# Feed-forward hidden dimension retiled from 128 to 126 rows per tile, with the down-projection block order and the weight packing rewritten to match

A Trainium2 kernel in Tile, reviewed for correctness before it was run.

## The reference

~~~python
import jax, jax.numpy as jnp
from jax import lax
import numpy as np
D_MODEL = 2048
BATCH = 1
SEQ = 256
DEPTH = 1
DEC_BATCH = 8
DEC_SEQ = 8
PAST_LEN = 2048
PAGE_SIZE = 128
D_MIX = D_MODEL
D_A = D_MIX // 2
A_HEADS = 8
A_EXPAND = 128
A_VDIM = D_A // A_HEADS
FORGET_DIM = A_HEADS * A_EXPAND
C_CONV = D_MIX - D_A
CONV_W = 31
CHUNK = 64
D_FF = 5632
MEM_LEN = 256
XA_HEADS = 4
XA_HDIM = 128
XA_DIM = XA_HEADS * XA_HDIM
D_IN = 2 * FORGET_DIM + 2 * D_A + 2 * C_CONV
EPS = 1e-6
FFN_RES = 0.5
kernel_name = 'hymba_hgrn2_conformer_macaron_step'
def rmsnorm(x, g):
    xf = x.astype(jnp.float32)
    y = xf * lax.rsqrt(jnp.mean(xf * xf, axis=-1, keepdims=True) + EPS)
    return (y * g.astype(jnp.float32)).astype(x.dtype)
def swiglu_ffn(x, wg, wu, wd):
    return (jax.nn.silu(x @ wg) * (x @ wu)) @ wd
def hgrn2_recurrence(q, k, logf, v, s0):
    N, L, H, E = q.shape
    DV = v.shape[-1]
    C = CHUNK if L % CHUNK == 0 else L
    nc = L // C
    def to_chunks(a):
        return a.reshape(N, nc, C, H, a.shape[-1]).transpose(1, 0, 3, 2, 4)
    causal = jnp.tril(jnp.ones((C, C), dtype=bool))[None, None, :, :, None]
    def step(S, inp):
        qc, kc, fc, vc = inp
        b = jnp.cumsum(fc, axis=2)
        decay = jnp.exp(jnp.where(causal, b[:, :, :, None, :] - b[:, :, None, :, :], -jnp.inf))
        A = jnp.einsum('nhte,nhtse,nhse->nhts', qc, decay, kc)
        o = jnp.einsum('nhts,nhsd->nhtd', A, vc) + jnp.einsum('nhte,nhed->nhtd', qc * jnp.exp(b), S)
        b_end = b[:, :, -1, :]
        k_to_end = kc * jnp.exp(b_end[:, :, None, :] - b)
        S = jnp.exp(b_end)[..., None] * S + jnp.einsum('nhse,nhsd->nhed', k_to_end, vc)
        return S, o
    S, o = lax.scan(step, s0, (to_chunks(q), to_chunks(k), to_chunks(logf), to_chunks(v)))
    o = o.transpose(1, 0, 3, 2, 4).reshape(N, L, H, DV)
    return o, S
def mixer(h, s0, buf0, lb, w_in, gnorm, conv_w, conv_b, ln_g, ln_b, w_out):
    N, L, _ = h.shape
    f32 = jnp.float32
    z = h @ w_in
    idx = [FORGET_DIM, 2 * FORGET_DIM, 2 * FORGET_DIM + D_A, 2 * FORGET_DIM + 2 * D_A,
           2 * FORGET_DIM + 2 * D_A + C_CONV]
    zq, zf, zi, zg, za, zb = jnp.split(z, idx, axis=-1)
    q = jax.nn.silu(zq.astype(f32)).reshape(N, L, A_HEADS, A_EXPAND)
    f = lb + (1.0 - lb) * jax.nn.sigmoid(zf.astype(f32))
    logf = jnp.log(f).reshape(N, L, A_HEADS, A_EXPAND)
    k = (1.0 - f).reshape(N, L, A_HEADS, A_EXPAND)
    v = zi.astype(f32).reshape(N, L, A_HEADS, A_VDIM)
    o, s_new = hgrn2_recurrence(q, k, logf, v, s0.astype(f32))
    o = rmsnorm(o, gnorm) * jax.nn.silu(zg.astype(f32).reshape(N, L, A_HEADS, A_VDIM))
    o_a = o.reshape(N, L, D_A)
    u = za.astype(f32) * jax.nn.sigmoid(zb.astype(f32))
    ucat = jnp.concatenate([buf0.astype(f32), u], axis=1)
    buf_new = ucat[:, ucat.shape[1] - (CONV_W - 1):]
    dw = lax.conv_general_dilated(ucat, conv_w.astype(f32)[:, None, :], (1,), 'VALID',
                                  dimension_numbers=('NWC', 'WIO', 'NWC'),
                                  feature_group_count=C_CONV) + conv_b.astype(f32)
    mu = jnp.mean(dw, axis=-1, keepdims=True)
    var = jnp.mean(jnp.square(dw - mu), axis=-1, keepdims=True)
    ln = (dw - mu) * lax.rsqrt(var + EPS) * ln_g.astype(f32) + ln_b.astype(f32)
    o_b = jax.nn.silu(ln)
    out = jnp.concatenate([o_a, o_b], axis=-1).astype(h.dtype) @ w_out
    return out, s_new.astype(s0.dtype), buf_new.astype(buf0.dtype)
def mem_kv(mem, g, wk, wv):
    N, M, _ = mem.shape
    mn = rmsnorm(mem, g)
    return (mn @ wk).reshape(N, M, XA_HEADS, XA_HDIM), (mn @ wv).reshape(N, M, XA_HEADS, XA_HDIM)
def cross_attn(h, mk, mv, wq, wo):
    N, L, _ = h.shape
    q = (h @ wq).reshape(N, L, XA_HEADS, XA_HDIM)
    s = jnp.einsum('nlhd,nmhd->nhlm', q.astype(jnp.float32), mk.astype(jnp.float32)) * (XA_HDIM ** -0.5)
    p = jax.nn.softmax(s, axis=-1)
    o = jnp.einsum('nhlm,nmhd->nlhd', p, mv.astype(jnp.float32)).reshape(N, L, XA_DIM)
    return o.astype(h.dtype) @ wo
def block(x, mk, mv, s0, buf0, lb, p):
    (n_f1, f1_g, f1_u, f1_d, n_mix, w_in, gnorm, conv_w, conv_b, ln_g, ln_b, w_out,
     n_xa, xa_q, xa_o, n_f2, f2_g, f2_u, f2_d) = p
    x = x + FFN_RES * swiglu_ffn(rmsnorm(x, n_f1), f1_g, f1_u, f1_d)
    m, s_new, buf_new = mixer(rmsnorm(x, n_mix), s0, buf0, lb, w_in, gnorm, conv_w, conv_b, ln_g, ln_b, w_out)
    x = x + m
    x = x + cross_attn(rmsnorm(x, n_xa), mk, mv, xa_q, xa_o)
    x = x + FFN_RES * swiglu_ffn(rmsnorm(x, n_f2), f2_g, f2_u, f2_d)
    return x, s_new, buf_new
def setup_inputs(seed: int = 0) -> dict:
    key = jax.random.key(seed)
    ks = iter(jax.random.split(key, 48))
    def nrm(shape, scale):
        return scale * jax.random.normal(next(ks), shape, jnp.float32)
    def gain(shape):
        return 1.0 + nrm(shape, 0.05)
    return {
        'x_prompt': nrm((BATCH, SEQ, D_MODEL), 1.0),
        'x_sample': nrm((DEC_BATCH, DEC_SEQ, D_MODEL), 1.0),
        'mem_prompt': nrm((BATCH, MEM_LEN, D_MODEL), 1.0),
        'state_hgrn': nrm((DEPTH, DEC_BATCH, A_HEADS, A_EXPAND, A_VDIM), 0.1),
        'state_conv': nrm((DEPTH, DEC_BATCH, CONV_W - 1, C_CONV), 0.5),
        'cache_mem_k': nrm((DEPTH, DEC_BATCH, MEM_LEN, XA_HEADS, XA_HDIM), 1.0),
        'cache_mem_v': nrm((DEPTH, DEC_BATCH, MEM_LEN, XA_HEADS, XA_HDIM), 1.0),
        'norm_ffn1': gain((DEPTH, D_MODEL)),
        'ffn1_w_gate': nrm((DEPTH, D_MODEL, D_FF), D_MODEL ** -0.5),
        'ffn1_w_up': nrm((DEPTH, D_MODEL, D_FF), D_MODEL ** -0.5),
        'ffn1_w_down': nrm((DEPTH, D_FF, D_MODEL), D_FF ** -0.5),
        'norm_mix': gain((DEPTH, D_MODEL)),
        'w_in': nrm((DEPTH, D_MODEL, D_IN), D_MODEL ** -0.5),
        'hgrn_lb': nrm((DEPTH + 1, FORGET_DIM), 0.5),
        'hgrn_gnorm': gain((DEPTH, A_VDIM)),
        'conv_w': nrm((DEPTH, CONV_W, C_CONV), CONV_W ** -0.5),
        'conv_b': nrm((DEPTH, C_CONV), 0.02),
        'conv_ln_g': gain((DEPTH, C_CONV)),
        'conv_ln_b': nrm((DEPTH, C_CONV), 0.02),
        'w_out': nrm((DEPTH, D_MIX, D_MODEL), D_MIX ** -0.5),
        'norm_xattn': gain((DEPTH, D_MODEL)),
        'norm_mem': gain((DEPTH, D_MODEL)),
        'xattn_wq': nrm((DEPTH, D_MODEL, XA_DIM), D_MODEL ** -0.5),
        'xattn_wk': nrm((DEPTH, D_MODEL, XA_DIM), D_MODEL ** -0.5),
        'xattn_wv': nrm((DEPTH, D_MODEL, XA_DIM), D_MODEL ** -0.5),
        'xattn_wo': nrm((DEPTH, XA_DIM, D_MODEL), XA_DIM ** -0.5),
        'norm_ffn2': gain((DEPTH, D_MODEL)),
        'ffn2_w_gate': nrm((DEPTH, D_MODEL, D_FF), D_MODEL ** -0.5),
        'ffn2_w_up': nrm((DEPTH, D_MODEL, D_FF), D_MODEL ** -0.5),
        'ffn2_w_down': nrm((DEPTH, D_FF, D_MODEL), D_FF ** -0.5),
        'norm_final': gain((D_MODEL,)),
    }
def reference(x_prompt, x_sample, mem_prompt, state_hgrn, state_conv, cache_mem_k, cache_mem_v,
              norm_ffn1, ffn1_w_gate, ffn1_w_up, ffn1_w_down,
              norm_mix, w_in, hgrn_lb, hgrn_gnorm, conv_w, conv_b, conv_ln_g, conv_ln_b, w_out,
              norm_xattn, norm_mem, xattn_wq, xattn_wk, xattn_wv, xattn_wo,
              norm_ffn2, ffn2_w_gate, ffn2_w_up, ffn2_w_down, norm_final):
    lb_all = jnp.cumsum(jax.nn.softmax(hgrn_lb.astype(jnp.float32), axis=0), axis=0)
    B = x_prompt.shape[0]
    xp, xs = x_prompt, x_sample
    sh_p, sc_p, mk_p, mv_p, sh_s, sc_s = [], [], [], [], [], []
    for l in range(DEPTH):
        p = (norm_ffn1[l], ffn1_w_gate[l], ffn1_w_up[l], ffn1_w_down[l],
             norm_mix[l], w_in[l], hgrn_gnorm[l], conv_w[l], conv_b[l], conv_ln_g[l], conv_ln_b[l], w_out[l],
             norm_xattn[l], xattn_wq[l], xattn_wo[l],
             norm_ffn2[l], ffn2_w_gate[l], ffn2_w_up[l], ffn2_w_down[l])
        lb = lb_all[l]
        mk, mv = mem_kv(mem_prompt, norm_mem[l], xattn_wk[l], xattn_wv[l])
        s0 = jnp.zeros((B, A_HEADS, A_EXPAND, A_VDIM), state_hgrn.dtype)
        b0 = jnp.zeros((B, CONV_W - 1, C_CONV), state_conv.dtype)
        xp, s_new, b_new = block(xp, mk, mv, s0, b0, lb, p)
        sh_p.append(s_new); sc_p.append(b_new); mk_p.append(mk.astype(cache_mem_k.dtype)); mv_p.append(mv.astype(cache_mem_v.dtype))
        xs, s_new, b_new = block(xs, cache_mem_k[l], cache_mem_v[l], state_hgrn[l], state_conv[l], lb, p)
        sh_s.append(s_new); sc_s.append(b_new)
    y_prompt = rmsnorm(xp, norm_final)
    y_sample = rmsnorm(xs, norm_final)
    return (y_prompt, y_sample, jnp.stack(sh_p), jnp.stack(sc_p), jnp.stack(mk_p), jnp.stack(mv_p),
            jnp.stack(sh_s), jnp.stack(sc_s))
_drawn_inputs = setup_inputs
def setup_inputs(seed=0):
    import zlib
    import numpy as np
    out = dict(_drawn_inputs(seed))
    spreads = {}
    factors = {'hgrn_gnorm': 3.158,
     'conv_b': 3.677,
     'conv_ln_b': 7.799,
     'norm_xattn': 8.0,
     'norm_ffn2': 3.359}
    for name, (base, spread) in spreads.items():
        noise = np.random.default_rng([zlib.crc32(name.encode()), seed]).standard_normal(out[name].shape)
        drawn = base * np.exp(spread * noise) if base else spread * noise
        out[name] = __import__('jax').numpy.asarray(drawn.astype(out[name].dtype))
    for name, factor in factors.items():
        out[name] = (out[name] * factor).astype(out[name].dtype)
    return out
~~~

## The kernel before

This version passed the check below.

Parts that the change does not touch are left out, as marked.

~~~python
import contextlib
import dataclasses
import numpy as np
import concourse.bacc as bacc
import concourse.bass as bass
import concourse.tile as tile
from concourse import bass_utils, mybir
F32 = mybir.dt.float32
F32R = mybir.dt.float32r
U8 = mybir.dt.uint8
AF = mybir.ActivationFunctionType
ALU = mybir.AluOpType
AX = mybir.AxisListType
P = 128
DM = 2048
KT = DM // P
FF = 5632
FT = FF // P
NP = 256
NS = 64
T = NP + NS
NSEQ = 8
TS = 8
NH = 8
NC = 8
TAPS = 31
PAD = TAPS - 1
USEQ = PAD + TS
UW = PAD + NP + NSEQ * USEQ
XH = 4
MEM = 256
XCUTS = ((0, 1), (1, 2), (2, 4), (4, 6), (6, 8), (8, 12), (12, 16))
HEAD = 5
EPS = 1e-6
PARTS = [8, 8, 8, 8, 8, 4]
LEVELS = [(0, T), (1, T), (2, T), (4, T), (8, NP), (16, NP), (32, NP)]
V_NORM = {"ffn1": 0, "mix": 16, "xattn": 32, "mem": 48, "ffn2": 64, "final": 80}
V_LB = 96
V_GN = 112
V_CB = 113
V_LG = 121
V_LBIAS = 129
V_CW = 137
V_TOT = V_CW + TAPS * NC
G_TOT = 2 * 3 * FT + 8 + 48 + 16 + 4 + 4
CRATE = 1.5
HRATE = 1.15
OUTPARTS = [list(range(7)), list(range(8, 16)) + [7]]
def out_order():
    for part, tiles in enumerate(OUTPARTS):
        behind = 0 if part else 3
        order = [(n, kt) for n in range(behind) for kt in tiles[:-1]] + [(n, tiles[-1]) for n in range(behind)]
        order += [(n, kt) for n in range(behind, KT) for kt in tiles]
        for n, kt in order:
            yield n, kt, kt == tiles[0], kt == tiles[-1], part
def mixer_order():
    convs = [("c", i) for i in range(NC)]
    heads = [("h", i) for i in range(NH)]
    return convs[:1] + [p for pair in zip(convs[1:], heads) for p in pair] + heads[-1:]
def restride(ap, offset, dims):
    base = ap.ap
    return dataclasses.replace(ap, offset=ap.offset + offset, ap=[list(base[0])] + [list(d) for d in dims])
def hymba(tc, A, O):
    nc = tc.nc
    count = [0]
    def tl(pool, shape, dt, tag, bufs):
        count[0] += 1
        return pool.tile(shape, dt, tag=tag, name=f"{tag}_{count[0]}", bufs=bufs)
    def after(ins, first):
        tc.add_manual_dep(
            ins.ins,
            first.ins.name,
            mybir.DependencyInfo(mybir.DependencyClass.NoSync, mybir.DependencyReason.DATA),
            reason="accumulation",
        )
    with (
        tc.tile_pool(name="const", bufs=1) as cp,
        tc.tile_pool(name="main", bufs=1) as mp,
        tc.tile_pool(name="psum", bufs=1, space=bass.MemoryType.PSUM) as pp,
    ):
        def phase(name):
            return tc.tile_pool(name=name, bufs=1, reuse_waits="tile")
        def acc():
            return tl(pp, [P, 512], F32, "acc", 4)
        def sm():
            return tl(pp, [P, 512], F32, "sm", 4)
        vec = cp.tile([P, V_TOT], F32, name="vec")
        x0 = cp.tile([P, KT + T], F32, name="x0")
        xparts = [x0[:, KT:].unsqueeze(1)]
        for k0, k1 in XCUTS[1:]:
            xparts.append(cp.tile([P, k1 - k0, T], F32, name=f"x{k0}"))
        xs = [xp[:, k - k0, :] for (k0, k1), xp in zip(XCUTS, xparts) for k in range(k0, k1)]
        ones = cp.tile([P, P], F32, name="ones")
        ident = cp.tile([P, P], F32, name="ident")
        eps = cp.tile([P, 1], F32, name="eps")
        msk = cp.tile([P, len(LEVELS), T], U8, name="msk")
        vmask = cp.tile([P, 2], F32, name="vmask")
        sel = cp.tile([P, NS], F32, name="sel")
        at = [cp.tile([P, T], F32, name=f"at{i}") for i in range(2)]
        lb = cp.tile([P, NH], F32, name="lb")
        oml = cp.tile([P, NH], F32, name="oml")
        noml = cp.tile([P, NH], F32, name="noml")
        kT = cp.tile([P, XH, MEM], F32, name="kT")
        vM = cp.tile([P, 2, 512], F32, name="vM")
        rmem = cp.tile([P, MEM], F32, name="rmem")
        def norm(name, k):
            c = V_NORM[name] + k
            return vec[:, c : c + 1]
        def split(hi, lo, src):
            nc.scalar.copy(hi, src)
            nc.vector.tensor_tensor(lo, src, hi.bitcast(F32), ALU.subtract)
        def pair(tag, w=T):
            return (tl(mp, [P, w], F32R, tag + "h", 16), tl(mp, [P, w], F32R, tag + "l", 17 if tag == "h" else 16))
        fetched = [0]
        units = []
        upos = [0]
        ahead = [4]
        def load(cuts=(0, 1024)):
# ... lines 119 to 122 left out
            fetched[0] += 1
            return raw
        def halves():
            units.append((tl(mp, [P, 1024], F32R, "whi", 4), tl(mp, [P, 1024], F32R, "wlo", 4)))
            return units[-1]
        early = []
        def fetch():
            with tc.high_priority():
                raw = early.pop(0) if early else load()
                split(*halves(), raw)
        def unit():
            while len(units) < 2 * G_TOT and len(units) < upos[0] + ahead[0]:
                fetch()
            u = units[upos[0]]
            units[upos[0]] = None
            upos[0] += 1
            return u
        queues = []
        def pump():
            for q in queues:
                q["due"] = q.get("due", 0) + q["rate"]
                while q["due"] >= 1:
                    q["due"] -= 1
                    while q["jobs"]:
                        try:
                            with tc.high_priority() if q.get("first") else contextlib.nullcontext():
                                next(q["jobs"][0])
                            break
                        except StopIteration:
                            q["jobs"].pop(0)
        def drain():
            while any(q["jobs"] for q in queues):
                pump()
            queues.clear()
        mms = [0]
        pace = [4]
        def tick(n):
            mms[0] += n
            if mms[0] >= pace[0]:
                mms[0] -= pace[0]
                pump()
        def mm3(out, w, kk, xh, xl, first, last):
            hi = w[0][:, kk * P : (kk + 1) * P]
            lo = w[1][:, kk * P : (kk + 1) * P]
            nc.tensor.matmul(out, hi, xh, start=first, stop=False)
            nc.tensor.matmul(out, hi, xl, start=False, stop=False)
            nc.tensor.matmul(out, lo, xh, start=False, stop=last)
            tick(1)
        def strip(xg, ps, between=None):
            for half in range(2):
                if half and between is not None:
                    between()
                w = unit()
                for kk in range(8):
                    k = half * 8 + kk
                    mm3(ps, w, kk, *xg[k], k == 0, k == KT - 1)
        def root(r, ps, n):
            v = tl(mp, [P, r.shape[-1]], F32, "sq", 2)
            a = sm()[:, : r.shape[-1]]
            nc.scalar.activation(r, ps, AF.Sqrt, bias=eps, scale=1.0 / n)
            nc.scalar.activation(v, ps, AF.Identity, bias=eps, scale=1.0 / n)
            nc.vector.reciprocal(r, r)
            nc.scalar.activation(a, r, AF.Square)
            nc.vector.scalar_tensor_tensor(a, v, -0.5, a, ALU.mult, ALU.mult)
            nc.vector.scalar_tensor_tensor(r, a, 1.5, r, ALU.add, ALU.mult)
        class Stat:
            def __init__(self, tail=False):
                self.n = 0
                self.tail = tail
            def add(self, x):
                if self.n == 0:
                    self.total = tl(mp, [P, T], F32, "ssq", 1)
                    nc.scalar.activation(self.total, x, AF.Square)
                else:
                    s = tl(mp, [P, T], F32, "sq", 2)
                    nc.scalar.activation(s, x, AF.Square)
                    if self.n < KT - 1 or not self.tail:
                        nc.gpsimd.tensor_tensor(self.total, self.total, s, ALU.add)
                    else:
                        self.last = s
                self.n += 1
            def rstd(self):
                ps = sm()
                nc.tensor.matmul(ps[:, :T], ones, self.total, start=True, stop=not self.tail)
                if self.tail:
                    nc.tensor.matmul(ps[:, :T], ones, self.last, start=False, stop=True)
                r = tl(mp, [P, T], F32, "r", 1)
                root(r, ps[:, :T], DM)
                return r
        def scaled_split(k, name, gain=None):
            h, l = pair("xg")
            gain = norm(name, k) if gain is None else gain
            nc.scalar.activation(h, xs[k], AF.Copy, scale=gain)
            nc.vector.scalar_tensor_tensor(l, xs[k], gain, h.bitcast(F32), ALU.mult, ALU.subtract)
            return h, l
        def ffn(pool, xg, root_of, done, setup=None, head=None, close=None):
            def gate(pg, r):
                t = tl(pool, [P, T], F32, "fa", 2)
                nc.vector.tensor_tensor(t, pg[:, :T], r, ALU.mult)
                nc.scalar.activation(t, t, AF.Silu)
                nc.vector.tensor_tensor(t, t, r, ALU.mult)
                return t
            def up(pu, t):
                hp = pair("h")
                h = tl(pool, [P, T], F32, "fb", 2)
                nc.vector.tensor_tensor(h, pu[:, :T], t, ALU.mult)
                split(*hp, h)
                return hp
            for pi, np_ in enumerate(PARTS):
                last_part = pi == len(PARTS) - 1
                hs = []
                if pi == 0 and head is not None:
                    r, strips_ = head(xg)
                    for pg, pu in strips_:
                        t = gate(pg, r)
                        if pu is None:
                            pu = acc()
                            strip(xg, pu[:, :T])
                        hs.append(up(pu, t))
                while len(hs) < np_:
                    if last_part and close is not None:
                        close(len(hs))
                    pg = acc()
                    strip(xg, pg[:, :T])
                    if pi == 0 and not hs:
                        r = root_of()
                    t = gate(pg, r)
                    pu = acc()
                    strip(xg, pu[:, :T])
                    hs.append(up(pu, t))
                w = None
                if last_part and close is not None:
                    close(np_)
                late = []
                for n in range(KT):
                    if n * np_ % 8 == 0:
                        w = unit()
                    ps = acc()
                    if last_part and n < 2:
                        late.append(ps)
                        for kk in range(np_ - 1):
                            mm3(ps[:, :T], w, n * np_ + kk, *hs[kk], kk == 0, False)
                        if n == 0:
                            continue
                        for m, ps in enumerate(late):
                            mm3(ps[:, :T], w, m * np_ + np_ - 1, *hs[np_ - 1], False, True)
                            nc.vector.scalar_tensor_tensor(xs[m], ps[:, :T], 0.5, xs[m], ALU.mult, ALU.add)
                            done(m)
                        continue
                    for kk in range(np_):
                        mm3(ps[:, :T], w, n * np_ % 8 + kk, *hs[kk], kk == 0, kk == np_ - 1)
                    nc.vector.scalar_tensor_tensor(xs[n], ps[:, :T], 0.5, xs[n], ALU.mult, ALU.add)
                    if last_part:
                        done(n)
                if pi == 0 and setup is not None:
                    setup(pool)
        def first_strips(xg):
            with tc.manual_schedule():
                nc.gpsimd.memset(ones, 1.0)
                nc.gpsimd.memset(eps, EPS)
                warm = sm()
                for _ in range(8):
                    nc.tensor.matmul(warm[:, :P], ones, ones, start=True, stop=True)
                table = cp.tile([P, 1], F32, name="table")
                nc.scalar.copy(table, eps)
                nc.sync.dma_start(x0, A["x"][:, : KT + T])
                def load_x(i, queue):
                    k0, k1 = XCUTS[i]
                    queue.dma_start(xparts[i].rearrange("p a b -> p (a b)"), A["x"][:, KT + k0 * T : KT + k1 * T])
                load_x(1, nc.scalar)
                nblocks = KT * HEAD
                raws = [load((0, 256, 1024)), load()]
                load_x(2, nc.sync)
                raws.append(load())
                parts = list(range(3, len(XCUTS)))
                sq = []
                def x_tile(k):
                    if k:
                        xg.append(scaled_split(k, "ffn1", x0[:, k : k + 1]))
                    else:
                        h, l = pair("xg")
                        gain = x0[:, :1]
                        nc.vector.tensor_scalar(h, xs[0], gain, None, ALU.mult)
                        nc.vector.scalar_tensor_tensor(l, xs[0], gain, h.bitcast(F32), ALU.mult, ALU.subtract)
                        xg.append((h, l))
                def square(k):
                    if k == 0:
                        sq.append(tl(mp, [P, T], F32, "ssq", 1))
                        nc.scalar.activation(sq[0], xs[0], AF.Square)
                    else:
                        q = tl(mp, [P, T], F32, "sq", 2)
                        nc.scalar.activation(q, xs[k], AF.Square)
                        nc.vector.tensor_tensor(sq[0], sq[0], q, ALU.add)
                def cast(u, a, b):
                    if a == 0:
                        halves()
                    hi, lo = units[u]
                    split(hi[:, a:b], lo[:, a:b], raws[u][:, a:b])
                    if b == 1024:
                        if fetched[0] < nblocks // 8 + 4:
                            raws.append(load())
                        if parts:
                            load_x(parts.pop(0), nc.sync)
                        if len(raws) == 8:
                            nc.sync.dma_start(vec, A["vec"])
                work = []
                for k in range(KT):
                    work.append((k * HEAD, 0, x_tile, (k,)))
                    if k > 2:
                        work.append((k * HEAD + 2, 2, square, (k - 3,)))
                work += [(nblocks - 8 + 2 * k, 2, square, (KT - 3 + k,)) for k in range(3)]
                for u in range(nblocks // 8 + 2):
                    step = 256 if u == 0 else 512 if u == 1 else 1024
                    for a in range(0, 1024, step):
                        work.append((u * 8 + a // P, 1, cast, (u, a, a + step)))
                work.sort(key=lambda z: z[:2])
                ps = [sm() for _ in range(2)] + [acc() for _ in range(HEAD - 2)]
                for i in range(nblocks):
                    while work and work[0][0] <= i + 8:
                        _, _, f, args = work.pop(0)
                        f(*args)
                    if i % 8 == 0:
                        w = units[upos[0]]
                        units[upos[0]] = None
                        upos[0] += 1
                    k = i // HEAD
                    mm3(ps[i % HEAD][:, :T], w, i % 8, *xg[k], k == 0, k == KT - 1)
                while work:
                    _, _, f, args = work.pop(0)
                    f(*args)
                early.extend(raws[len(units) :])
                tot = sm()
                nc.tensor.matmul(tot[:, :T], ones, sq[0], start=True, stop=True)
                r = tl(mp, [P, T], F32, "r", 1)
                root(r, tot[:, :T], DM)
            tc.no_sync_barrier()
            ps.append(None)
            return r, list(zip(ps[::2], ps[1::2]))
        mems = []
        def setup(fp):
            nc.sync.dma_start(ident, A["ident"])
            nc.sync.dma_start(vmask, A["vmask"])
            nc.sync.dma_start(sel, A["sel"])
            for i0 in range(0, len(LEVELS), 3):
                i1 = min(i0 + 3, len(LEVELS))
                t = tl(fp, [P, 3, T], F32, "t4k", 2)
                nc.sync.dma_start(t[:, : i1 - i0], A["msk"][:, i0:i1, :])
                nc.vector.tensor_copy(msk[:, i0:i1, :], t[:, : i1 - i0])
            nc.gpsimd.memset(at[0], 0.0)
            nc.gpsimd.memset(at[1], 0.0)
            l0 = vec[:, V_LB : V_LB + NH]
            l1 = vec[:, V_LB + NH : V_LB + 2 * NH]
            lmax = cp.tile([P, NH], F32, name="lmax")
            le0 = cp.tile([P, NH], F32, name="le0")
            le1 = cp.tile([P, NH], F32, name="le1")
# ... lines 378 to 381 left out
            nc.scalar.activation(le1, le1, AF.Exp)
            nc.vector.tensor_tensor(le1, le0, le1, ALU.add)
            nc.vector.reciprocal(le1, le1)
            nc.vector.tensor_tensor(lb, le0, le1, ALU.mult)
            nc.vector.tensor_scalar(oml, lb, -1.0, 1.0, ALU.mult, ALU.add)
            nc.vector.tensor_scalar(noml, lb, 1.0, None, ALU.subtract)
            mtot = tl(fp, [P, 1024], F32, "mtot", 1)
            for g in range(4):
                m = fp.tile([P, 4, MEM], F32, name=f"mem{g}")
# ... lines 391 to 393 left out
                if g == 0:
                    nc.scalar.activation(mtot, flat, AF.Square)
                else:
                    s = tl(fp, [P, 1024], F32, "t4k", 2)
                    nc.scalar.activation(s, flat, AF.Square)
                    nc.gpsimd.tensor_tensor(mtot, mtot, s, ALU.add)
            nc.gpsimd.tensor_tensor(mtot[:, :512], mtot[:, :512], mtot[:, 512:], ALU.add)
            nc.gpsimd.tensor_tensor(mtot[:, :MEM], mtot[:, :MEM], mtot[:, MEM:512], ALU.add)
            ps = sm()
            nc.tensor.matmul(ps[:, :MEM], ones, mtot[:, :MEM], start=True, stop=True)
            root(rmem, ps[:, :MEM], DM)
        with phase("ffn1") as fp:
            stat1 = Stat(True)
            mpairs = []
            def mem_tiles(n):
                for k in range(len(mpairs), n):
                    mx = mems[k // 4][:, k % 4, :]
                    nc.vector.scalar_tensor_tensor(mx, mx, norm("mem", k), rmem, ALU.mult, ALU.mult)
                    mpairs.append(pair("h", MEM))
                    split(*mpairs[k], mx)
            order = contextlib.ExitStack()
            def close(n):
                if n == PARTS[-1]:
                    order.enter_context(tc.manual_schedule(engines={mybir.EngineType.PE}))
                else:
                    mem_tiles(3 * n)
            ffn(fp, [], None, lambda n: stat1.add(xs[n]), setup, first_strips, close)
            mem_tiles(KT)
            pv = [acc() for _ in range(4)]
            xg = []
            for k in range(KT):
                mh, ml = mpairs[k]
                w = unit()
                for mt in range(2):
                    a = slice(mt * P, (mt + 1) * P)
                    for i in range(2):
                        b = slice(i * 512, i * 512 + 512)
                        ps = pv[2 * i + mt]
                        nc.tensor.matmul(ps, mh[:, a], w[0][:, b], start=k == 0, stop=False)
                        nc.tensor.matmul(ps, mh[:, a], w[1][:, b], start=False, stop=False)
                        nc.tensor.matmul(ps, ml[:, a], w[0][:, b], start=False, stop=k == KT - 1)
                if k == 2:
                    r = stat1.rstd()
                    for n in range(KT):
                        t = tl(fp, [P, T], F32, "gt", 2)
                        nc.vector.scalar_tensor_tensor(t, xs[n], norm("mix", n), r, ALU.mult, ALU.mult)
                        hp = pair("xg")
                        split(*hp, t)
                        xg.append(hp)
            for mt in range(2):
                nc.scalar.copy(vM[:, mt, :], pv[mt])
# ... lines 445 to 448 left out
            nc.sync.dma_start(O["mk"], kM)
            order.close()
        with phase("mixer") as wk:
            def tmp(tag, bufs=2, w=T):
                return tl(wk, [P, w], F32, tag, bufs)
            ones_r = wk.tile([P, P], F32R, name="ones_r")
            nc.scalar.copy(ones_r, ones)
            qpad = wk.tile([P, NSEQ, 32], F32, name="qpad")
            nc.gpsimd.memset(qpad, 0.0)
            kpad = wk.tile([P, P], F32, name="kpad")
            nc.gpsimd.memset(kpad, 0.0)
            vpad = wk.tile([P, P], F32, name="vpad")
            nc.gpsimd.memset(vpad, 0.0)
            dws = [None] * NC
            csum = []
            oc = [None] * KT
            def keys():
                for h in range(XH):
# ... lines 467 to 471 left out
            def conv_in(c):
                u = tl(wk, [P, UW], F32, "u", 3)
                nc.gpsimd.memset(u[:, :PAD], 0.0)
                nc.sync.dma_start(u[:, PAD + NP :], A["conv"][c])
                pa, pb = acc(), acc()
                strip(xg, pa[:, :T])
                if c == 0:
                    keys()
                strip(xg, pb[:, :T])
                us = u[:, PAD + NP :].rearrange("p (s j) -> p s j", j=USEQ)
                sg = tmp("sg", 1)
# ... lines 483 to 586 left out
            def to_tokens(srcs, tag, bufs):
# ... lines 588 to 593 left out
                return out
            def head(h, s0, f, qk, late):
                q, k = qk[:, :T], qk[:, T:]
                a = at[h % 2]
# ... lines 598 to 772 left out
        with phase("xattn") as ap:
# ... lines 774 to 778 left out
            pm = ap.tile([P, 1024], F32, name="pm")
            nc.gpsimd.memset(pm, 0.0)
            for h in range(XH):
                qm = ap.tile([P, NSEQ, 32], F32, name=f"qm{h}")
# ... lines 783 to 840 left out
            def attend_sample(j):
# ... lines 842 to 868 left out
                for mc in range(2):
                    for i4 in range(4):
                        for c in range(4):
# ... lines 872 to 874 left out
                            nc.tensor.matmul(
                                po[c * 32 : (c + 1) * 32, :P],
                                pm[:, b : b + 32],
                                kv["cv", j, i // 2][:, v0 : v0 + P],
                                start=mc == 0 and i4 == 0,
                                stop=mc == 1 and i4 == 3,
                                tile_position=(0, c * 32),
                            )
                on = tl(ap, [P, P], F32, "on", 1)
                nc.vector.tensor_scalar(on, po[:, :P], sums, None, ALU.mult)
                yield
                pt = sm()
# ... lines 887 to 904 left out
            stat = Stat()
            xg = []
            for n in range(KT):
                if n % 2 == 0:
                    w = unit()
                ps = acc()
                for kk in range(XH):
                    mm3(ps[:, :T], w, n % 2 * 4 + kk, *os_[kk], kk == 0, kk == XH - 1)
                nc.vector.tensor_tensor(xs[n], ps[:, :T], xs[n], ALU.add)
                xg.append(scaled_split(n, "ffn2"))
                stat.add(xs[n])
        with phase("ffn2") as fp:
            prev, stat1 = stat, Stat(True)
            def last(n):
                stat1.add(xs[n])
                if n < KT - 1:
                    nc.scalar.activation(xs[n], xs[n], AF.Copy, scale=norm("final", n))
                if n == 1:
                    warm = cp.tile([P, 1], F32, name="warm")
                    nc.scalar.activation(warm, stat1.total[:, :1], AF.Sqrt)
            ffn(fp, xg, prev.rstd, last)
            blocks = (0, P, T - P)
            ps = sm()
            first = None
            for src in (stat1.total, stat1.last):
                for b, t0 in enumerate(blocks):
                    ins = nc.tensor.matmul(
                        ps[:, b : b + 1],
                        src[:, t0 : t0 + P],
                        ones[:, :1],
                        start=first is None,
                        stop=True,
                        skip_group_check=True,
                    )
                    if first is None:
                        first = ins
                    else:
                        after(ins, first)
            small = [tl(fp, [P, 3], F32, "small", 3) for i in range(3)]
            s, v, q = small
            nc.scalar.activation(s, ps[:, :3], AF.Sqrt, bias=eps, scale=1.0 / DM)
            nc.vector.tensor_scalar(v, ps[:, :3], 1.0 / DM, EPS, ALU.mult, ALU.add)
            nc.scalar.activation(xs[KT - 1], xs[KT - 1], AF.Copy, scale=norm("final", KT - 1))
            nc.vector.reciprocal(s, s)
            nc.vector.tensor_tensor(q, s, s, ALU.mult)
            nc.vector.scalar_tensor_tensor(q, v, -0.5, q, ALU.mult, ALU.mult)
            nc.vector.scalar_tensor_tensor(s, q, 1.5, s, ALU.add, ALU.mult)
            warm = sm()
            for _ in range(5):
                nc.tensor.matmul(warm[:, :P], stat1.last[:, :P], ident, start=True, stop=True)
            pr = sm()
            for b, cols in enumerate((slice(0, P), slice(0, P), slice(P - NS, P))):
                nc.tensor.matmul(
                    pr[:, blocks[b] + cols.start : blocks[b] + P], s[:, b : b + 1].to_broadcast([P, P]), ident[:, cols], start=True, stop=True
                )
            order = (0, *range(3, len(XCUTS))[::-1], 2, 1)
            for i in order:
                (k0, k1), y = XCUTS[i], xparts[i]
                nc.vector.tensor_tensor(y, y, pr[:, :T].unsqueeze(1).to_broadcast([P, k1 - k0, T]), ALU.mult)
                nc.sync.dma_start(O["y"][:, k0:k1, :], y)
def strips(w):
    k, n = w.shape
    a = w.reshape(k // P, P, n // P, P).transpose(2, 1, 0, 3)
    return a.reshape(n // P, P, k)
def downs(w):
    out = []
    f0 = 0
    for np_ in PARTS:
        a = w[f0 * P : (f0 + np_) * P].reshape(np_, P, KT, P).transpose(2, 1, 0, 3)
        g = 16 // np_
        a = a.reshape(KT // g, g, P, np_ * P).transpose(0, 2, 1, 3)
        out.append(a.reshape(KT // g, P, 2048))
        f0 += np_
    return out
def ffn_groups(w_gate, w_up, w_down, head=0):
    g, u, d = strips(w_gate), strips(w_up), downs(w_down)
    out = []
    both = [w[j] for j in range(FT) for w in (g, u)]
    if head:
        a = np.stack(both[:head], axis=1)
        a = a.reshape(P, head, KT, P).transpose(0, 2, 1, 3).reshape(P, -1, 2048)
        out.append(a.transpose(1, 0, 2))
    f0 = 0
    for pi, np_ in enumerate(PARTS):
        out += [w[None] for w in both[max(2 * f0, head) : 2 * (f0 + np_)]]
        out.append(d[pi])
        f0 += np_
    return out
def pack(i):
    f = {k: np.asarray(v) for k, v in i.items()}
    groups = ffn_groups(f["ffn1_w_gate"][0], f["ffn1_w_up"][0], f["ffn1_w_down"][0], HEAD)
    kv = np.concatenate([f["xattn_wv"][0], f["xattn_wk"][0]], axis=1)
    groups.append(kv.reshape(8, 2, P, 1024).transpose(0, 2, 1, 3).reshape(8, P, 2048))
    win = strips(f["w_in"][0])
    for kind, j in mixer_order():
        cols = (32 + j, 40 + j) if kind == "c" else (8 + j, j, 16 + j, 24 + j)
        groups += [win[c : c + 1] for c in cols]
    wout = strips(f["w_out"][0])
    wout = wout.reshape(KT, P, KT, P)
    a = np.concatenate([wout[n, :, kt, :] for n, kt, _, _, _ in out_order()], axis=1).reshape(P, -1, 2048)
    groups.append(a.transpose(1, 0, 2))
    groups.append(strips(f["xattn_wq"][0]))
    wo = strips(f["xattn_wo"][0])
    groups.append(wo.reshape(4, 4, P, 512).transpose(0, 2, 1, 3).reshape(4, P, 2048))
    groups += ffn_groups(f["ffn2_w_gate"][0], f["ffn2_w_up"][0], f["ffn2_w_down"][0])
    w = np.concatenate(groups, axis=0)
    x = np.concatenate([f["x_prompt"][0], f["x_sample"].reshape(NS, DM)], axis=0)
    x = x.T.reshape(KT, P, T).transpose(1, 0, 2).reshape(P, KT * T)
    x = np.concatenate([f["norm_ffn1"].reshape(KT, P).T, x], axis=1)
    mem = np.ascontiguousarray(f["mem_prompt"][0].T.reshape(KT, P, MEM).transpose(1, 0, 2)).reshape(P, 4, 1024)
    def cols(v):
        return v.reshape(-1, P).T
    vec = np.concatenate(
        [cols(f[n]) for n in ("norm_ffn1", "norm_mix", "norm_xattn", "norm_mem", "norm_ffn2", "norm_final")]
        + [cols(f[n]) for n in ("hgrn_lb", "hgrn_gnorm", "conv_b", "conv_ln_g", "conv_ln_b")]
        + [f["conv_w"][0].reshape(TAPS, NC, P).transpose(2, 1, 0).reshape(P, NC * TAPS)],
        axis=1,
    )
    s0 = np.ascontiguousarray(f["state_hgrn"][0].transpose(1, 2, 0, 3))
    buf = np.zeros((NC, P, NSEQ, USEQ), np.float32)
    buf[:, :, :, :PAD] = f["state_conv"][0].reshape(NSEQ, PAD, NC, P).transpose(2, 3, 0, 1)
    ck = f["cache_mem_k"][0].reshape(4, 2, MEM, 2, 2, P).transpose(3, 0, 5, 1, 4, 2)
    cv = f["cache_mem_v"][0].reshape(4, 2, 2, P, 2, 2, P).transpose(4, 0, 3, 1, 2, 5, 6)
    msk = np.zeros((P, len(LEVELS), T), np.float32)
    rows = np.arange(P)[:, None]
    for t0 in (0, P, NP):
        n = min(P, T - t0)
        s = rows if t0 == 0 else NP - 1 - rows if t0 == P else T - P + rows
        t = t0 + np.arange(n)[None, :]
        for j, (H, wd) in enumerate(LEVELS):
            if t0 >= wd:
                continue
            if H == 0:
                m = s == t
            else:
                m = (s // (2 * H) == t // (2 * H)) & (s % (2 * H) < H) & (t % (2 * H) >= H)
            msk[:, j, t0 : t0 + n] = m
    vmask = np.zeros((P, 2), np.float32)
    for j in range(2):
        for c in range(4):
            vmask[32 * c + j * TS : 32 * c + (j + 1) * TS, j] = 1.0
    sel = np.zeros((P, NS), np.float32)
    for j in range(NS):
        sel[j // 16 * 32 + j % 16, j] = 1.0
    return {
        "w": w,
        "x": x,
        "mem": mem,
        "vec": np.ascontiguousarray(vec),
        "s0": s0,
        "conv": buf.reshape(NC, P, NSEQ * USEQ),
        "ck": np.ascontiguousarray(ck).reshape(2, 4, P, 1024),
        "cv": np.ascontiguousarray(cv).reshape(2, 4, P, 1024),
        "ident": np.eye(P, dtype=np.float32),
        "msk": msk,
        "vmask": vmask,
        "sel": sel,
    }
OUTS = {
    "y": (P, KT, T),
    "sp": (NH, P, P),
    "ss": (NH, P, NSEQ, P),
# ... lines 1067 to 1070 left out
def kernel(**inputs):
    arrays = {"in_" + k: v for k, v in pack(inputs).items()}
    nc = bacc.Bacc("TRN2", target_bir_lowering=False, num_devices=1, dynamic_dma_scratch_size=1024)
    A = {
        k[3:]: nc.dram_tensor(k, v.shape, mybir.dt.from_np(v.dtype), kind="ExternalInput").ap()
        for k, v in arrays.items()
    }
    O = {k: nc.dram_tensor("out_" + k, s, F32, kind="ExternalOutput").ap() for k, s in OUTS.items()}
    with tile.TileContext(nc) as tc:
        hymba(tc, A, O)
    res = bass_utils.run_bass_kernel_spmd(nc, [arrays], core_ids=[0]).results[0]
    got = {k: np.asarray(res["out_" + k]) for k in OUTS}
    y = got["y"].transpose(2, 1, 0).reshape(T, DM)
    conv = got["conv"]
    cs = conv[:, :, PAD:].reshape(NC, P, NSEQ, USEQ)[:, :, :, TS:]
    return (
        np.ascontiguousarray(y[:NP]).reshape(1, NP, DM),
        np.ascontiguousarray(y[NP:]).reshape(NSEQ, TS, DM),
        got["sp"].reshape(1, 1, NH, P, P),
        np.ascontiguousarray(conv[:, :, :PAD].transpose(2, 0, 1)).reshape(1, 1, PAD, NC * P),
        np.ascontiguousarray(got["mk"].transpose(1, 0, 2)).reshape(1, 1, MEM, XH, P),
        np.ascontiguousarray(got["mv"].transpose(1, 0, 2)).reshape(1, 1, MEM, XH, P),
        np.ascontiguousarray(got["ss"].transpose(2, 0, 1, 3)).reshape(1, NSEQ, NH, P, P),
        np.ascontiguousarray(cs.transpose(2, 3, 0, 1)).reshape(1, NSEQ, PAD, NC * P),
    )
~~~

## The change

The hidden dimension of both SwiGLU blocks is cut into 45 tiles of 126 units instead of 44 tiles of 128. The tail and the two spare rows of each block are zero-padded on the host. A shared `down_order` now drives both the packing in `downs` and the matmul loop, so parts whose tile count does not divide 16 still stream as full 8-block weight units. The last part keeps its trick of holding back the final hidden tile for the first two outputs.

~~~diff
--- before.py
+++ after.py
@@ -14,9 +14,10 @@
 P = 128
 DM = 2048
 KT = DM // P
 FF = 5632
-FT = FF // P
+HT = 126
+FT = -(-FF // HT)
 NP = 256
 NS = 64
 T = NP + NS
 NSEQ = 8
@@ -31,9 +32,9 @@
 MEM = 256
 XCUTS = ((0, 1), (1, 2), (2, 4), (4, 6), (6, 8), (8, 12), (12, 16))
 HEAD = 5
 EPS = 1e-6
-PARTS = [8, 8, 8, 8, 8, 4]
+PARTS = [8, 8, 8, 8, 8, 5]
 LEVELS = [(0, T), (1, T), (2, T), (4, T), (8, NP), (16, NP), (32, NP)]
 V_NORM = {"ffn1": 0, "mix": 16, "xattn": 32, "mem": 48, "ffn2": 64, "final": 80}
 V_LB = 96
 V_GN = 112
@@ -44,8 +45,13 @@
 V_TOT = V_CW + TAPS * NC
 G_TOT = 2 * 3 * FT + 8 + 48 + 16 + 4 + 4
 CRATE = 1.5
 HRATE = 1.15
+def down_order(pi):
+    np_ = PARTS[pi]
+    behind = 2 if pi == len(PARTS) - 1 else 0
+    order = [(n, kk) for n in range(behind) for kk in range(np_ - 1)] + [(n, np_ - 1) for n in range(behind)]
+    return order + [(n, kk) for n in range(behind, KT) for kk in range(np_)]
 OUTPARTS = [list(range(7)), list(range(8, 16)) + [7]]
 def out_order():
     for part, tiles in enumerate(OUTPARTS):
         behind = 0 if part else 3
@@ -160,23 +166,23 @@
             mms[0] += n
             if mms[0] >= pace[0]:
                 mms[0] -= pace[0]
                 pump()
-        def mm3(out, w, kk, xh, xl, first, last):
-            hi = w[0][:, kk * P : (kk + 1) * P]
-            lo = w[1][:, kk * P : (kk + 1) * P]
+        def mm3(out, w, kk, xh, xl, first, last, rows=P, cols=P):
+            hi = w[0][:rows, kk * P : kk * P + cols]
+            lo = w[1][:rows, kk * P : kk * P + cols]
             nc.tensor.matmul(out, hi, xh, start=first, stop=False)
             nc.tensor.matmul(out, hi, xl, start=False, stop=False)
             nc.tensor.matmul(out, lo, xh, start=False, stop=last)
             tick(1)
-        def strip(xg, ps, between=None):
+        def strip(xg, ps, between=None, cols=P):
             for half in range(2):
                 if half and between is not None:
                     between()
                 w = unit()
                 for kk in range(8):
                     k = half * 8 + kk
-                    mm3(ps, w, kk, *xg[k], k == 0, k == KT - 1)
+                    mm3(ps[:cols], w, kk, *xg[k], k == 0, k == KT - 1, cols=cols)
         def root(r, ps, n):
             v = tl(mp, [P, r.shape[-1]], F32, "sq", 2)
             a = sm()[:, : r.shape[-1]]
             nc.scalar.activation(r, ps, AF.Sqrt, bias=eps, scale=1.0 / n)
@@ -216,17 +222,17 @@
             nc.vector.scalar_tensor_tensor(l, xs[k], gain, h.bitcast(F32), ALU.mult, ALU.subtract)
             return h, l
         def ffn(pool, xg, root_of, done, setup=None, head=None, close=None):
             def gate(pg, r):
-                t = tl(pool, [P, T], F32, "fa", 2)
-                nc.vector.tensor_tensor(t, pg[:, :T], r, ALU.mult)
+                t = tl(pool, [HT, T], F32, "fa", 2)
+                nc.vector.tensor_tensor(t, pg[:HT, :T], r[:HT], ALU.mult)
                 nc.scalar.activation(t, t, AF.Silu)
-                nc.vector.tensor_tensor(t, t, r, ALU.mult)
+                nc.vector.tensor_tensor(t, t, r[:HT], ALU.mult)
                 return t
             def up(pu, t):
-                hp = pair("h")
-                h = tl(pool, [P, T], F32, "fb", 2)
-                nc.vector.tensor_tensor(h, pu[:, :T], t, ALU.mult)
+                hp = tuple(z[:HT] for z in pair("h"))
+                h = tl(pool, [HT, T], F32, "fb", 2)
+                nc.vector.tensor_tensor(h, pu[:HT, :T], t, ALU.mult)
                 split(*hp, h)
                 return hp
             for pi, np_ in enumerate(PARTS):
                 last_part = pi == len(PARTS) - 1
@@ -236,45 +242,34 @@
                     for pg, pu in strips_:
                         t = gate(pg, r)
                         if pu is None:
                             pu = acc()
-                            strip(xg, pu[:, :T])
+                            strip(xg, pu[:, :T], cols=HT)
                         hs.append(up(pu, t))
                 while len(hs) < np_:
                     if last_part and close is not None:
                         close(len(hs))
                     pg = acc()
-                    strip(xg, pg[:, :T])
+                    strip(xg, pg[:, :T], cols=HT)
                     if pi == 0 and not hs:
                         r = root_of()
                     t = gate(pg, r)
                     pu = acc()
-                    strip(xg, pu[:, :T])
+                    strip(xg, pu[:, :T], cols=HT)
                     hs.append(up(pu, t))
-                w = None
                 if last_part and close is not None:
                     close(np_)
-                late = []
-                for n in range(KT):
-                    if n * np_ % 8 == 0:
+                open_ = {}
+                for i, (n, kk) in enumerate(down_order(pi)):
+                    if i % 8 == 0:
                         w = unit()
-                    ps = acc()
-                    if last_part and n < 2:
-                        late.append(ps)
-                        for kk in range(np_ - 1):
-                            mm3(ps[:, :T], w, n * np_ + kk, *hs[kk], kk == 0, False)
-                        if n == 0:
-                            continue
-                        for m, ps in enumerate(late):
-                            mm3(ps[:, :T], w, m * np_ + np_ - 1, *hs[np_ - 1], False, True)
-                            nc.vector.scalar_tensor_tensor(xs[m], ps[:, :T], 0.5, xs[m], ALU.mult, ALU.add)
-                            done(m)
-                        continue
-                    for kk in range(np_):
-                        mm3(ps[:, :T], w, n * np_ % 8 + kk, *hs[kk], kk == 0, kk == np_ - 1)
-                    nc.vector.scalar_tensor_tensor(xs[n], ps[:, :T], 0.5, xs[n], ALU.mult, ALU.add)
-                    if last_part:
-                        done(n)
+                    if kk == 0:
+                        open_[n] = acc()
+                    mm3(open_[n][:, :T], w, i % 8, *hs[kk], kk == 0, kk == np_ - 1, rows=HT)
+                    if kk == np_ - 1:
+                        nc.vector.scalar_tensor_tensor(xs[n], open_.pop(n)[:, :T], 0.5, xs[n], ALU.mult, ALU.add)
+                        if last_part:
+                            done(n)
                 if pi == 0 and setup is not None:
                     setup(pool)
         def first_strips(xg):
             with tc.manual_schedule():
@@ -345,9 +340,9 @@
                         w = units[upos[0]]
                         units[upos[0]] = None
                         upos[0] += 1
                     k = i // HEAD
-                    mm3(ps[i % HEAD][:, :T], w, i % 8, *xg[k], k == 0, k == KT - 1)
+                    mm3(ps[i % HEAD][:HT, :T], w, i % 8, *xg[k], k == 0, k == KT - 1, cols=HT)
                 while work:
                     _, _, f, args = work.pop(0)
                     f(*args)
                 early.extend(raws[len(units) :])
@@ -966,19 +961,22 @@
     k, n = w.shape
     a = w.reshape(k // P, P, n // P, P).transpose(2, 1, 0, 3)
     return a.reshape(n // P, P, k)
 def downs(w):
+    w = np.pad(w, ((0, FT * HT - FF), (0, 0))).reshape(FT, HT, KT, P)
+    w = np.pad(w, ((0, 0), (0, P - HT), (0, 0), (0, 0)))
     out = []
     f0 = 0
-    for np_ in PARTS:
-        a = w[f0 * P : (f0 + np_) * P].reshape(np_, P, KT, P).transpose(2, 1, 0, 3)
-        g = 16 // np_
-        a = a.reshape(KT // g, g, P, np_ * P).transpose(0, 2, 1, 3)
-        out.append(a.reshape(KT // g, P, 2048))
+    for pi, np_ in enumerate(PARTS):
+        a = np.concatenate([w[f0 + kk, :, n] for n, kk in down_order(pi)], axis=1)
+        out.append(a.reshape(P, -1, 2048).transpose(1, 0, 2))
         f0 += np_
     return out
+def hidden(w):
+    w = np.pad(w, ((0, 0), (0, FT * HT - FF))).reshape(DM, FT, HT)
+    return np.pad(w, ((0, 0), (0, 0), (0, P - HT))).reshape(DM, FT * P)
 def ffn_groups(w_gate, w_up, w_down, head=0):
-    g, u, d = strips(w_gate), strips(w_up), downs(w_down)
+    g, u, d = strips(hidden(w_gate)), strips(hidden(w_up)), downs(w_down)
     out = []
     both = [w[j] for j in range(FT) for w in (g, u)]
     if head:
         a = np.stack(both[:head], axis=1)
~~~

## The check

The check is the build for the chip, then a run in the instruction-level simulator with its race detector on. The run must end, and the outputs must be finite and agree with the reference within bounds. The ways it can end:

A. it passes
B. a data race: two accesses to the same memory (SBUF, PSUM or DRAM) that nothing orders, a PSUM bank conflict among them
C. a semaphore race: a wait that different increments can meet, or an increment or clear that is not ordered with a wait and can change what the wait sees
D. deadlock or hang: instructions wait on each other for ever, whether the build finds the cycle, the simulator stops, or the run times out
E. NaN or inf turns up in an output or on the way
F. wrong values: finite, but they differ from the reference by more than the check allows
G. a read of memory that was never written or still holds another tile's data, or an access out of bounds
H. the build refuses the kernel: no space, an operand or instruction that the hardware rules do not allow, or a check of the builder such as low-precision accumulation
I. the chip stops the program with an error

## The review, before the run

**Tiling and weight stream.** `FT = -(-FF // HT)` gives 45, and `PARTS` sums to 45. Gate, up and down each take 45 groups, because a part of `np_` tiles has 16·`np_` blocks, which is `np_` groups of 2048 columns. The 5-tile part has 80 blocks, or 10 units. `G_TOT` follows `FT`, so fetches and consumption agree. The head still uses 5 groups and 10 units. Safe.

**Layouts.** `hidden` pads each 126-column tile to 128, and `downs` pads the rows in the same way. `downs` and the kernel both walk `down_order(pi)`, so block `i % 8` of each unit is the right one. In the last part the order is (0,0..3), (1,0..3), (0,4), (1,4), then n = 2 onward. `kk == 0` starts and `kk == np_ - 1` stops each accumulation. Safe.

**Unwritten rows.** Gate and up matmuls write `ps[:cols]` with 126 rows. `gate` and `up` read `[:HT]`. The pair is sliced by `tuple(z[:HT] for z in pair("h"))`, and the down matmul uses `rows=HT` on both halves of the weight. Rows 126 and 127 are never read. The 38 padded hidden units give silu(0)·0 = 0. Safe.

**PSUM.** At most two `open_` accumulators are held out of four `acc` buffers, each in its own bank. The head still uses two `sm` and three `acc`. Safe.

**Operand rules.** An fp32r matmul with 126 stationary columns or 126 contraction rows is new here. Both counts are even and start at partition 0. No rule in view forbids it, so a small doubt remains.

**Slots of tag `hh`: the place that deserves the least trust.** `pair` gives the high half 16 buffers and the low half of tag `h` 17. The memory tiles share this tag through `mpairs.append(pair("h", MEM))`. In ffn1's last part, each trip calls `close(len(hs))`, which runs `mem_tiles(3 * n)` unless `n == PARTS[-1]`.

- Before: `PARTS[-1]` was 4, so the calls were n = 0..3 and made 9 memory pairs. With four hidden pairs that is 13 live high tiles in 16 slots. The remaining memory pairs were made after the down loop, when hidden slots could be released.
- After: `PARTS[-1]` is 5, so n = 4 also runs `mem_tiles(12)`. The order of first writes is hs0, mem 0–2, hs1, mem 3–5, hs2, mem 6–8, hs3, mem 9–11, hs4.
- Ahead of hs4 there are 4 + 12 = 16 live high tiles, which fill every slot. hs4's `nc.scalar.copy(hi, src)` needs a seventeenth. The low half just fits in 17.

None of the sixteen can be released first. hs0..hs3 are read by the down matmuls of every n up to 15. `close(5)` has entered `tc.manual_schedule(engines={mybir.EngineType.PE})`, so TensorE keeps program order. Blocks (0,4) and (1,4) read hs4 and stand ahead of every n ≥ 2 read of hs0..hs3.

Apart from the subtraction in their own `split`, the memory pairs are read only in the `pv` loop, which comes later still in the same manual order. The memory writes depend only on `rmem`, `vec` and loaded data, so nothing holds them back. They also precede hs4 in the tag's write order.

The cycle is closed: hs4 waits for a slot, the slot waits for matmuls, and those matmuls queue behind one that reads hs4. Slot allocation should find this while the kernel is built. Earlier parts hold only 8 hidden pairs at a time, plus the previous part's pairs as they drain. ffn2 passes no `close`, so it does not have this pressure.

**Races and semaphores.** Tile derives the dependencies, and the diff adds no manual ones. Safe.

Chances: A 4%, B 1%, C 0.5%, D 88%, E 0.5%, F 1.5%, G 1%, H 3%, I 0.5%.

Forecast: D.

## The result

The version deadlocked.

~~~text
DeadlockException: Deadlock detected!
Tile hh_1224_8875 (needed by I-8879, InstTensorCopy from kernel.py::116) is waiting for a slot of tag 'hh' of pool 'main' (bufs=16); all of that tag's slots are held by hh_1128_8287, hh_1131_8294, hh_1133_8299, hh_1135_8304, hh_1152_8434, hh_1155_8441, hh_1157_8446, hh_1159_8451, hh_1176_8581, hh_1179_8588, hh_1181_8593, hh_1183_8598, hh_1200_8728, hh_1203_8735, hh_1205_8740, hh_1207_8745.
Tile whi_1241_8960 (needed by I-8962, InstTensorCopy from kernel.py::116) is waiting for a slot of tag 'whi' of pool 'main' (bufs=4); all of that tag's slots are held by whi_1219_8817, whi_1222_8847, whi_1228_8885, whi_1233_8917.
Tile raw_1258_9072 (needed by I-9073, InstDMACopy from kernel.py::128) is waiting for a slot of tag 'raw' of pool 'main' (bufs=3); all of that tag's slots are held by raw_1240_8958, raw_1245_8993, raw_1252_9033.
If the tiles on a line above must be live at the same time, raise bufs= for their tag or give some of them another tag.
  line 1077, in kernel: with tile.TileContext(nc) as tc:
~~~

## The repair

A later version passed the same check. Against the failing version:

~~~diff
--- before.py
+++ after.py
@@ -405,19 +405,19 @@
                     mx = mems[k // 4][:, k % 4, :]
                     nc.vector.scalar_tensor_tensor(mx, mx, norm("mem", k), rmem, ALU.mult, ALU.mult)
                     mpairs.append(pair("h", MEM))
                     split(*mpairs[k], mx)
             order = contextlib.ExitStack()
             def close(n):
                 if n == PARTS[-1]:
                     order.enter_context(tc.manual_schedule(engines={mybir.EngineType.PE}))
                 else:
-                    mem_tiles(3 * n)
+                    mem_tiles(min(3 * n, KT - PARTS[-1]))
             ffn(fp, [], None, lambda n: stat1.add(xs[n]), setup, first_strips, close)
             mem_tiles(KT)
             pv = [acc() for _ in range(4)]
             xg = []
             for k in range(KT):
                 mh, ml = mpairs[k]
                 w = unit()
                 for mt in range(2):
                     a = slice(mt * P, (mt + 1) * P)
~~~

## Why

**The lines.** `close(n)` skips the memory tiles only when `n == PARTS[-1]`; every other call runs `mem_tiles(3 * n)`. The change made `PARTS[-1]` 5 instead of 4. The untouched `else` branch therefore gained a trip, n = 4, which asks for 12 memory pairs. Those pairs come from `pair("h", MEM)`, the same tag as the hidden tiles, and its high half has 16 slots.

**Demand, in code order.** In ffn1's last part the first writes of tag `hh` are one hidden tile followed by three memory tiles, four times over, and then hs4. That makes 4 + 12 = 16 high tiles before hs4, which needs a seventeenth slot. Before the change the calls ended at n = 3, giving 9 memory tiles and 4 hidden ones, or 13.

**The message shows the same pattern.** Counting `tl` calls, `up` takes three numbers (high, low, `fb`) and each memory pair takes two. So hh_1128 is hs0, and 1131, 1133 and 1135 are memory tiles 0–2. The holders repeat this at 1152, 1176 and 1200. The waiter hh_1224 is hs4. The low half is not listed: hs4's low tile would be the seventeenth in 17 slots, and its write reads the high half, so it was not yet due.

**Why no holder leaves.** All sixteen holders stand earlier in code order than hs4, and hs4's first write waits for one of them. The hidden four are read by the down matmuls of every n up to 15. Apart from the subtraction in their own `split`, the memory twelve are read only in the `pv` loop that follows.

TensorE keeps code order from `close(5)` on. Blocks 0–7 are (0,0..3) and (1,0..3). Block 8 is (0,4), which reads hs4. All later reads of hs0..hs3 stand behind it.

**The other two lines are consequences.** With `ahead` at 4, the numbers run on from hs4. The down loop's first `unit()` creates whi_1228, block 8 creates whi_1233, and block 16 creates whi_1241. The four holders are thus the down loop's second to fifth units.

The first down unit is no longer among them, so blocks 0–7 had been scheduled. The second, whi_1219, is held because block 8 cannot go. raw_1240, raw_1245 and raw_1252 are the loads made at blocks 16, 24 and 32. raw_1240 waits to be cast into whi_1241, the other two queue behind it, and raw_1258 (block 40) finds all three `raw` slots taken.

**The repair.** `mem_tiles(min(3 * n, KT - PARTS[-1]))` caps the memory pairs at 11 while the hidden tiles are live. Then 4 + 11 = 15 high tiles precede hs4, which takes the sixteenth slot. Pairs 11–15 are made by `mem_tiles(KT)` after the down loop, in the five slots that hs0..hs4 give up.

This cures the fault: it removes the excess demand and touches no check. The cap works because `KT` equals the literal 16 that `pair` gives the tag, and nothing ties the two together. The retiling itself (126 rows, `down_order`, the packing) is unchanged in the version that passed, so it is not wrong in itself, though it is what raised `PARTS[-1]` to 5.

**Not settled.** Whether dropping the manual order on TensorE would have avoided the deadlock is not run. The code suggests it would not. Each output holds one of four `acc` buffers until its hs4 block, so the outputs past the fourth could not read hs0..hs3 either. A seventeenth `hh` slot should also suffice if space allows (not run).

## On a chip

No program reaches the chip: the exception is raised on leaving `TileContext`, while the kernel is built. The objection is still a real one, since by the code no schedule that keeps the tag's first writes in code order fits these slots. If the same waits were emitted by hand they could never be met, which the Trainium skill's "Debugging Trainium Hangs" names among the usual causes of a kernel hang; this was not run.

## The review in hindsight

The review was right. The deciding step was to follow `PARTS[-1]` out of the rewritten code into the untouched `close`, and to list tag `hh` in first-write order: "Ahead of hs4 there are 4 + 12 = 16 live high tiles, which fill every slot." The tool's sixteen holders are that list, tile for tile. The remark that "The low half just fits in 17" agrees with the message, which names `hh` and not `hl`, though it is not proved by it, since hs4's low half cannot be written before its high half.

It then closed the cycle by showing that blocks (0,4) and (1,4) stand ahead of the later reads of hs0..hs3. The held weight units agree with a stop at block 8.

One thing is incomplete. The review rests the cycle on `tc.manual_schedule` alone. The four `acc` buffers appear to close it as well, and a reader could wrongly conclude that lifting the manual order would have been a repair. The small doubt about 126-wide fp32r operands is closed by the later version, which keeps them and passes.

## What to carry to other kernels

When a change alters a count such as the length of the last part, look up every use of that constant in untouched code, above all equality tests that decide how often a branch runs. For each tag shared by two kinds of tile, list the first writes in code order and compare the live total with the tag's slots at the worst moment, counting the high and low halves separately. Work made early to fill idle time under a tag that the main path shares needs a cap stated in terms of the slots that the main path still has to take, or enough slots for both.
